# A change to a kernel

A Trainium2 kernel in raw Bass. Each change is traced through the code before it is run; then its result is given, and at the end why.

## The inputs

From the reference program:

~~~python
D_MODEL = 1024
BATCH = 1
SEQ = 128
DEPTH = 2
DEC_BATCH = 1
DEC_SEQ = 512
PAST_LEN = 128
F32 = jnp.float32
GRID_W = 64
POS_BASE = 10000.0
N_DIR = 2
N_EVEN = (DEPTH + 1) // 2
N_ODD = DEPTH // 2
N_MOD = 6
CHUNK = 64
SHORT_CONV = 3
NORM_EPS = 1e-6
A_HEAD_DIM = 128
A_WIDTH = D_MODEL // 2
A_HEADS = A_WIDTH // A_HEAD_DIM
A_FGATE_LO = 3.0
A_FGATE_HI = 6.0
A_COLS = (A_WIDTH, A_WIDTH, A_WIDTH, A_WIDTH, 2 * N_DIR * A_HEADS)
A_IN = sum(A_COLS)
B_HEAD_DIM = 64
B_WIDTH = D_MODEL // 2
B_HEADS = B_WIDTH // B_HEAD_DIM
B_DECAY_RANK = 64
B_AAA_RANK = 64
B_GATE_RANK = 128
B_DECAY_SCALE = 0.606531
B_W0_LO = -6.5
B_W0_HI = -1.5
B_LN_EPS = 64e-5
B_COLS = (B_WIDTH, B_WIDTH, B_WIDTH, N_DIR * B_DECAY_RANK, B_AAA_RANK, B_GATE_RANK)
B_IN = sum(B_COLS)
EVEN_IN = A_IN + B_IN
C_INNER = 2 * D_MODEL
C_HEAD_DIM = 64
C_HEADS = C_INNER // C_HEAD_DIM
C_GROUPS = 8
C_STATE = 128
C_BC = C_GROUPS * C_STATE
C_XBC = C_INNER + 2 * C_BC
ODD_IN = sum(ODD_COLS)
~~~

The reference program's inputs, by name, type and shape:

~~~text
x_prompt: float32 [1, 128, 1024]
x_sample: float32 [1, 512, 1024]
state_mlstm_c: float32 [1, 1, 2, 4, 128, 128]
state_mlstm_n: float32 [1, 1, 2, 4, 128]
state_mlstm_m: float32 [1, 1, 2, 4]
state_rwkv: float32 [1, 1, 2, 8, 64, 64]
state_ssd: float32 [1, 1, 2, 32, 64, 128]
c: float32 [1, 1024]
c_ctx: float32 [1024]
mod_w: float32 [2, 1024, 6144]
mod_b: float32 [2, 6144]
norm_w: float32 [2, 2, 1024]
ffn_w_in: float32 [2, 1024, 5632]
ffn_w_out: float32 [2, 2816, 1024]
ev_w_in: float32 [1, 1024, 3920]
ev_a_conv_w: float32 [1, 3, 1024]
ev_a_conv_b: float32 [1, 1024]
ev_a_gate_b: float32 [1, 2, 2, 4]
ev_a_norm_w: float32 [1, 512]
ev_b_mu: float32 [1, 1856]
ev_b_w0: float32 [1, 2, 512]
ev_b_w_up: float32 [1, 2, 64, 512]
ev_b_a0: float32 [1, 512]
ev_b_a_up: float32 [1, 64, 512]
ev_b_g_up: float32 [1, 128, 512]
ev_b_k_k: float32 [1, 512]
ev_b_k_a: float32 [1, 512]
ev_b_u: float32 [1, 2, 512]
ev_b_ln_w: float32 [1, 512]
ev_b_ln_b: float32 [1, 512]
ev_w_out: float32 [1, 1024, 1024]
od_w_in: float32 [1, 1024, 6208]
od_conv_w: float32 [1, 3, 4096]
od_conv_b: float32 [1, 4096]
od_dt_bias: float32 [1, 2, 32]
od_a_log: float32 [1, 2, 32]
od_d: float32 [1, 32]
od_norm_w: float32 [1, 2048]
od_w_out: float32 [1, 2048, 1024]
final_norm_w: float32 [1024]
~~~

## The kernel

This version passes the check below. Parts that the changes do not touch are left out, as marked.

~~~python
from contextlib import ExitStack, contextmanager
import concourse.bass as bass
from concourse import mybir
ALU = mybir.AluOpType
ACT = mybir.ActivationFunctionType
AX_X = mybir.AxisListType.X
F32 = mybir.dt.float32
P = 128
DM = 1024
KD = DM // P
LATN, CTXN = 512, 128
T = LATN + CTXN
LAT, CTX = slice(0, LATN), slice(LATN, T)
PAD = 644
PLAT, PCTX = slice(1, 1 + LATN), slice(LATN + 2, LATN + 2 + CTXN)
NCH = T // P
CT = NCH - 1
# ... lines 18 to 26 left out
R64 = 64
def chunk(c):
    return slice(c * P, (c + 1) * P)
def pchunk(c):
    a = 1 + c * P if c < CT else PCTX.start
    return slice(a, a + P)
def p64(c):
    a = 1 + c * R64 if c < 8 else PCTX.start + (c - 8) * R64
# ... lines 35 to 41 stand in the diff
C_POSC = C_POSR + 4 * 8
NCONST = C_POSC + 4 * 64
V_MODB, V_NORM = 0, 96
V_CW, V_CB, V_AN, V_MU, V_W0, V_A0, V_KK, V_KA, V_U, V_LW, V_LB, V_FIN = (
    128, 152, 160, 164, 179, 187, 191, 195, 199, 207, 211, 215)
V_OCW, V_OCB = 256, 352
V_ONW, V_C, V_N = 384, 400, 416
NVT = 4
class Count:
    def __init__(self, eng, sem, n=0):
        self.eng, self.sem, self.n, self.turn = eng, sem, n, 0
    def next(self, by=1):
        self.n += by
        self.eng.wait_ge(self.sem, self.turn + self.n)
    def done(self, ins):
        ins.then_inc(self.sem, 1)
        self.next()
@contextmanager
def turns(eng, n, counts):
    start = [c.n for c, _ in counts]
# ... lines 62 to 71 left out
def _build(ctx, nc, a, outs):
    V, A, E = nc.vector, nc.scalar, nc.tensor
    def sb(name, shape):
        return ctx.enter_context(nc.sbuf_tensor(name, shape, F32))
    def sem(name):
        return ctx.enter_context(nc.semaphore(name))
    const = sb("const", [P, NCONST])
# ... lines 79 to 85 stand in the diff
    posr = const[:, C_POSR:C_POSC].rearrange("p (f r) -> p f r", f=4)
    posc = const[:, C_POSC:NCONST].rearrange("p (f r) -> p f r", f=4)
    vec = sb("vec", [P, NVT * P])
    mod = sb("mod", [P, 96, 2])
    x = sb("x", [P, KD, T])
    ring = sb("ring", [P, 4, KD, P])
    amp = sb("amp", [P, KD, 2])
    rstd = sb("rstd", [P, T])
# ... lines 94 to 100 stand in the diff
        n = 1
        for s in shape:
            n *= s
        v = arena[:, top[0]:top[0] + n]
        top[0] += n
        assert top[0] <= NAR, top[0]
        if len(shape) == 2:
            v = v.rearrange("p (a b) -> p a b", a=shape[0])
        elif len(shape) == 3:
            v = v.rearrange("p (a b c) -> p a b c", a=shape[0], b=shape[1])
        elif len(shape) == 4:
            v = v.rearrange("p (a b c d) -> p a b c d", a=shape[0], b=shape[1], c=shape[2])
        return v
    bank = ctx.enter_context(nc.psum_tensor("bank", [P, 8, 512], F32))
# ... lines 115 to 120 left out
    at_end = {e: sem(f"{e}_stage_end") for e in ("pe", "act", "dve")}
# ... lines 122 to 124 left out
    la, lv = Count(None, act_chain), Count(None, dve_chain)
    def fence(me):
        eng = eng_of[me]
        eng.drain().then_inc(at_end[me], 1)
        stage_no[me] += 1
        for e in at_end:
            eng.wait_ge(at_end[e], stage_no[me])
    nloads = [0]
    def load(dst, src):
        eng_of["act"].dma_start(dst, src).then_inc(loaded, 16)
        nloads[0] += 1
    nstores = [0]
    def store(dst, src):
        eng_of["act"].dma_start(dst, src).then_inc(stored, 16)
        nstores[0] += 1
    stages = []
    unit0, out0 = [0], [0]
    def fetch(sp, s, q, src, kt, cols):
        sp.wait_ge(unit_done, q * 4 + s + 1)
        sp.dma_start(ring[:, s, 0:kt, 0:cols], src).then_inc(w_ready[s], 16)
    def unit(s, q, pr, v, rhs, kt, m=P, first=True, last=True):
# ... lines 146 to 149 left out
        for k in range(kt):
            st, en = first and k == 0, last and k == kt - 1
            E.matmul(pair[pr][0:m, 0:LATN], ring[:, s, k, 0:m], rhs[:, k, LAT], start=st, stop=en)
            mm = E.matmul(pair[pr][0:m, LATN:T], ring[:, s, k, 0:m], rhs[:, k, CTX], start=st, stop=en)
# ... lines 154 to 156 left out
    def stage_load():
# ... lines 158 to 162 left out
        def act(act):
            load(const[:, :], a["consts"])
            act.wait_ge(c_s, 1)
            def put(row, src, n):
                t, r = row // P, row % P
                load(rows[r:r + n, t, :], src)
# ... lines 169 to 196 left out
            for e in range(2):
                A.activation(dsk[64 * e:64 * e + 64, :], d_all[64 * e:64 * e + 64, e::2], ACT.Copy)
# ... lines 199 to 201 left out
        def dve(dve):
# ... lines 203 to 205 left out
            lv.done(V.memset(rstd[:, :], 0.0))
            for f in range(KD):
                pr = pairs[f % 2]
                dve.wait_ge(x_s, f + 1)
                if f < 4:
                    pos = posr[:, f, :].unsqueeze(2).to_broadcast([P, 8, 64])
# ... lines 212 to 229 left out
    def stage_mod():
# ... lines 231 to 250 left out
        def act(act):
            with turns(act, 12, []) as i:
                for o in range(2):
                    act.wait_ge(unit_done, i * 8 + (u0 + 4 * o + 4 + 4))
                    A.activation(mod[:, bass.ds(i * 8 + 4 * o, 4), :], pair[o][:, 0:8].rearrange("p (n s) -> p n s", s=2),
                                 ACT.Copy).then_inc(psum_free[o], 1)
# ... lines 257 to 264 left out
    def stage_norm(src, dst, kt, scale_at, weight, shift_at, name):
        sq_s, ss_s, m_s, rt_s, h_s = (sem(f"{name}_{n}") for n in ("squares", "sum", "mean", "root", "scaled"))
        sq = dst if kt == KD else take(2, T)
        ring2 = 0 if kt == KD else 2
        def act(act):
            for k in range(kt):
                if ring2 and k >= 2:
                    act.wait_ge(ss_s, k - 1)
                A.activation(sq[:, k % 2 if ring2 else k, :], src[:, k, :], ACT.Square).then_inc(sq_s, 1)
# ... lines 274 to 282 left out
        def pe(pe):
            for k in range(kt):
                pe.wait_ge(sq_s, k + 1)
# ... lines 286 to 288 left out
        def dve(dve):
# ... lines 290 to 297 left out
            for k in range(kt):
                if scale_at is not None:
                    for s, c in ((1, LAT), (0, CTX)):
                        ins = V.scalar_tensor_tensor(dst[:, k, c], src[:, k, c], amp[:, k, s:s + 1], rstd[:, c],
                                                     ALU.mult, ALU.mult)
                else:
                    ins = V.scalar_tensor_tensor(dst[:, k, :], src[:, k, :], weight[:, k:k + 1], rstd[:, :],
                                                 ALU.mult, ALU.mult)
                ins.then_inc(h_s, 1)
        return pe, act, dve
    def stage_even_in(h, qk, vo, pb, gates):
# ... lines 309 to 333 left out
        def act(act):
            q = u0 // 4
            def evac(i, q, s, tile, dst, padded):
                unit_wait(act, i + q, s)
                if padded:
                    A.activation(dst[:, tile, PLAT], pair[s % 2][:, LAT], ACT.Copy)
                    A.activation(dst[:, tile, PCTX], pair[s % 2][:, CTX], ACT.Copy).then_inc(psum_free[s % 2], 1)
                else:
                    A.activation(dst[:, tile, :], pair[s % 2][:, 0:T], ACT.Copy).then_inc(psum_free[s % 2], 1)
# ... lines 343 to 356 left out
            A.activation(pb[0:64, 14, PCTX], pair[0][0:64, CTX], ACT.Copy).then_inc(psum_free[0], 1)
            unit_wait(act, q, 3)
            A.activation(gates[0:16, :], pair[1][0:16, 0:T], ACT.Copy).then_inc(psum_free[1], 1)
# ... lines 360 to 397 left out
    def stage_mlstm(qk, vo, gates, ha, out_c, out_n, out_m):
# ... lines 399 to 406 left out
        ml, ms, me, dec, sc, wcol, tt = (take(2, NCH, 4) for _ in range(7))
# ... lines 408 to 426 left out
        def act(act):
# ... lines 428 to 435 left out
            for n, (c, d, k) in enumerate(order):
# ... lines 437 to 442 left out
                A.activation(fl(em), bank[:, 1, :], ACT.Exp, scale=-1.0).then_inc(q_s, 1)
                A.activation(fl(ee), fl(tmp), ACT.Exp, scale=-1.0).then_inc(e_s, 1)
# ... lines 445 to 520 left out
        def dve(dve):
# ... lines 522 to 561 left out
            lv.done(V.tensor_tensor(f2(dec), f2(tt), f2(me), ALU.subtract))
            lv.done(V.tensor_tensor(f2(sc), f2(ml), f2(me), ALU.subtract))
            lv.done(V.tensor_tensor(f2(wcol), f2(ecol), f2(ml), ALU.subtract))
# ... lines 565 to 573 left out
            for c in range(NCH):
                for n, buf in enumerate((ktok, vtok)):
# ... lines 576 to 582 left out
            for n, (c, d, k) in enumerate(order):
                lv.done(V.tensor_tensor(kw[:, :, :], ktok[:, c, :, :], wcol[:, d, c, :].unsqueeze(2).to_broadcast([P, 4, P]),
# ... lines 585 to 589 left out
                for h in range(4):
                    ins = V.tensor_scalar(tmp[:, h, :], bank[:, 0, h * P:(h + 1) * P], acol[:, d, c, h:h + 1], 0.0,
                                          ALU.subtract, ALU.max)
                ins.then_inc(rd_s, 1)
# ... lines 594 to 596 left out
                lv.done(V.tensor_tensor(ee[:, :, :], ee[:, :, :], mask[d].unsqueeze(1).to_broadcast([P, 4, P]), ALU.mult))
# ... lines 598 to 613 left out
                b4 = lambda v: v[:, d, c, :].unsqueeze(2).to_broadcast([P, 4, P + 1])
                for hh in range(2):
                    lv.done(V.tensor_tensor(ctmp[:, 2 * hh:2 * hh + 2, :],
                                            bank[:, 5 + hh, 0:2 * (P + 1)].rearrange("p (h t) -> p h t", h=2),
                                            sc[:, d, c, 2 * hh:2 * hh + 2].unsqueeze(2).to_broadcast([P, 2, P + 1]), ALU.mult))
# ... lines 619 to 632 left out
    def seen_first(order):
        out, seen = set(), set()
        for c, d, _ in order:
# ... lines 636 to 639 left out
    def stage_head_norm(y, onesm, n, eps, weight, bias, name, finish):
        s_s, x_s, v_s, r_s = (sem(f"{name}_{k}") for k in ("sum", "centred", "var", "root"))
        sq, rs = take(T), take(T)
# ... lines 643 to 657 left out
        def dve(dve):
            for j in range(4):
                t = y[:, j, :]
                dve.wait_ge(s_s, j + 1)
                lv.done(V.scalar_tensor_tensor(t, pairs[0][:, 0:T], -1.0 / n, t, ALU.mult, ALU.add))
# ... lines 663 to 665 left out
                lv.done(V.tensor_scalar(rs, pairs[1][:, 0:T], 1.0 / n, eps, ALU.mult, ALU.add))
                dve.sem_inc(x_s, 1)
                dve.wait_ge(r_s, j + 1)
                lv.done(V.reciprocal(rs, rs))
                lv.done(V.scalar_tensor_tensor(t, t, weight[:, j:j + 1], rs, ALU.mult, ALU.mult))
                if bias is not None:
                    lv.done(V.tensor_scalar(t, t, bias[:, j:j + 1], None, ALU.add))
                finish(dve, j)
# ... lines 674 to 680 stand in the diff
        pad2 = ((LAT, PLAT), (CTX, PCTX))
        def act(act):
            act.dma_start(wup, a["ev_b_w_up"][0].rearrange("d r n -> (d r) n")).then_inc(l_s, 16)
            act.dma_start(aup[0:64, :], a["ev_b_a_up"][0]).then_inc(l_s, 16)
            A.activation(pb[:, 12, 1:643], pb[:, 12, 1:643], ACT.Tanh)
            A.activation(pb[:, 13, 1:643], pb[:, 13, 1:643], ACT.Sigmoid).then_inc(t_s, 1)
            n = 0
            for j in range(4):
                for kind in range(3):
                    act.wait_ge(p_s, n + 1)
                    src = pair[n % 2][:, 0:T]
                    if kind == 0:
                        ins = A.activation(av[:, j, :], src, ACT.Sigmoid, bias=col(V_A0 + j))
                    else:
                        ins = A.activation(ld[:, kind - 1, j, :], src, ACT.Sigmoid, bias=col(V_W0 + 4 * (kind - 1) + j))
                    ins.then_inc(c_s, 1)
# ... lines 697 to 700 left out
        def pe(pe):
# ... lines 702 to 704 left out
            for j in range(4):
                for kind in range(3):
# ... lines 707 to 709 left out
                    r = (pb[0:64, 14], pb[0:64, 12], pb[64:128, 12])[kind]
# ... lines 711 to 719 left out
        def dve(dve):
            for j in range(4):
                for c, pc in pad2:
                    lv.done(V.tensor_scalar(kk[:, j, c], pb[:, 4 + j, pc], col(V_KK + j), None, ALU.mult))
                lv.done(V.tensor_tensor(tmp[:, 0, :], kk[:, j, :], kk[:, j, :], ALU.mult))
                dve.sem_inc(n_s, 1)
                dve.wait_ge(p_s, 12 + j + 1)
                lv.done(V.tensor_copy(tmp[:, 1, :], pairs[2][:, 0:T]))
# ... lines 728 to 731 left out
                lv.done(V.tensor_tensor(kk[:, j, :], kk[:, j, :], tmp[:, 1, :], ALU.mult))
            dve.wait_ge(c_s, 12)
            for j in range(4):
                lv.done(V.tensor_scalar(tmp[:, 0, :], av[:, j, :], -1.0, col(V_KA + j), ALU.add, ALU.mult))
                for c, pc in pad2:
                    lv.done(V.scalar_tensor_tensor(pb[:, 4 + j, pc], tmp[:, 0, c], 1.0, pb[:, 4 + j, pc],
                                                   ALU.add, ALU.mult))
                lv.done(V.tensor_tensor(av[:, j, :], av[:, j, :], kk[:, j, :], ALU.mult))
                for d in range(2):
                    lv.done(V.tensor_scalar(ld[:, d, j, :], ld[:, d, j, :], -DECAY, None, ALU.mult))
                    lv.done(V.tensor_tensor_scan(cum[:, d, j, :], rst, ld[:, d, j, :], 0.0, ALU.mult, ALU.add))
                c64 = lambda v: v[:, 1, j, :].rearrange("p (c t) -> p c t", t=R64)
                end = c64(cum)[:, :, R64 - 1:R64]
# ... lines 745 to 763 stand in the diff
        two = lambda name: [sem(f"rw_{name}_{d}") for d in "fb"]
# ... lines 765 to 771 stand in the diff
        flat = lambda v: v.rearrange("p j t -> p (j t)")
        steps = [(8, 9)] + [(9, 8)] + [(k, 7 - k) for k in range(8)]
        def gcol(d, j):
            return bank[:, 4 * d + j // 2, (j % 2) * 192:(j % 2) * 192 + 192]
        def vcol(d, j):
# ... lines 777 to 782 stand in the diff
                    mm = E.matmul(out[h, j, :], lhs[h, j, :], rhs[h, j, :], start=True, stop=True)
            return mm
        def act(act):
            for dd in range(2):
                for e in range(2):
                    act.dma_start(sin[e * 64:e * 64 + 64, dd], a["state_rwkv"][0, 0, dd].rearrange(
# ... lines 789 to 795 stand in the diff
                exps(0, d)
            for n in range(len(steps)):
                for l in range(1, 6):
                    for d in range(2):
                        if l == 1 and n + 1 < len(steps):
                            act.wait_ge(x_s[d], n + 1)
# ... lines 802 to 807 stand in the diff
                        for e in range(2):
                            store(out_s[0, 0, dd].rearrange("(j e) v k -> e v j k", e=2)[e],
                                  U[e * 64:e * 64 + 64, dd])
                    act.wait_ge(stored, 16 * nstores[0])
                    act.sem_inc(ld_s, 1)
        def pe(pe):
            pe.wait_ge(ld_s, 64)
            for d in range(2):
                for h in hp:
                    for j in js:
                        mm = E.matmul(wb[d][h, j, :], sin[h, d, j, :], i64[h, :], start=True, stop=True)
            mm.then_inc(io_s, 1)
            for n, cc in enumerate(steps):
                more = 1 if n > 1 else 0
                for d in range(2):
                    if n == 0:
                        pe.wait_ge(sc_s[d], 1)
                    pe.wait_ge(x_s[d], n + 1)
                    for h in hp:
                        for j in js:
                            E.matmul(vcol(d, j)[h], pb[h, 8 + j, p64(cc[d])], i64[h, :], start=True, stop=True)
# ... lines 829 to 852 stand in the diff
                            E.matmul(wb[d][h, j, :], pri[h, d, j, 0:64], S[h, d, j, :], start=True, stop=False)
                            mm = E.matmul(wb[d][h, j, :], gk[h, d, j, 0:64], vt[h, d, j, :], start=False, stop=True)
# ... lines 855 to 861 stand in the diff
                        for j in js:
                            o = xb[d][h, 0, j, :]
                            E.matmul(o, gk[h, d, j, 128:192], vt[h, d, j, :], start=True, stop=False)
                            E.matmul(o, gb[h, d, j, 128:192], U[h, d, j, :], start=False, stop=True)
                            o = xb[d][h, 1, j, :]
                            E.matmul(o, S[h, d, j, :], pri[h, d, j, 64:128], start=True, stop=False)
                            E.matmul(o, vt[h, d, j, :], gk[h, d, j, 64:128], start=False, stop=False)
                            mm = E.matmul(o, U[h, d, j, :], gb[h, d, j, 64:128], start=False, stop=True)
                    mm.then_inc(sq_s[d], 1)
                if n == 1:
                    for d in range(2):
                        pe.wait_ge(sc_s[d], 4 * n + 5)
                        for h in hp:
                            for j in js:
                                mm = E.matmul(wb[d][h, j, :], S[h, d, j, :], i64[h, :], start=True, stop=True)
                    mm.then_inc(io_s, 1)
        def dve(dve):
            dve.wait_ge(io_s, 1)
            sav = rwkv_saved
            for d in range(2):
# ... lines 882 to 887 stand in the diff
            def factors(n, d):
                c = steps[n][d]
# ... lines 890 to 896 stand in the diff
                V.tensor_copy(dend[:, d, :].unsqueeze(2), e2[:, d, :, e:e + 1]).then_inc(x_s[d], 1)
            def grams(dst, d, v):
                for half in range(2):
                    src = bank[:, d * 4 + half, 0:384].rearrange("p (j m t) -> p j m t", j=2, m=3)
                    V.tensor_tensor(dst[:, d, 2 * half:2 * half + 2, 0:128].rearrange("p j (m t) -> p j m t", m=2),
                                    src[:, :, 0:2, :], mk[:, d, :, :].unsqueeze(1).to_broadcast([P, 2, 2, R64]), ALU.mult)
                    if v:
                        V.tensor_copy(vt[:, d, 2 * half:2 * half + 2, :],
# ... lines 905 to 913 stand in the diff
                for d in range(2):
# ... lines 915 to 941 stand in the diff
                for d in range(2):
                    dve.wait_ge(sq_s[d], 3 * n + 2)
                    V.tensor_scalar(U[:, d], wb[d], -1.0, None, ALU.mult).then_inc(sc_s[d], 1)
                for d in range(2):
                    dve.wait_ge(sq_s[d], 3 * n + 3)
                    if n == 1:
                        dve.wait_ge(sc_s[d], 4 * n + 3)
                    lv.done(V.tensor_tensor(S[:, d], S[:, d], xb[d][:, 0], ALU.add))
                    V.tensor_tensor(S[:, d], S[:, d], dend[:, d, :].unsqueeze(2).to_broadcast([P, 4, R64]),
                                    ALU.mult).then_inc(sc_s[d], 1)
                    t = slice(cc[d] * R64, cc[d] * R64 + R64)
                    if cc[d] in seen:
                        V.tensor_tensor(y[:, :, t], y[:, :, t], xb[d][:, 1], ALU.add).then_inc(sc_s[d], 1)
                    else:
                        V.tensor_copy(y[:, :, t], xb[d][:, 1]).then_inc(sc_s[d], 1)
                        seen.add(cc[d])
                    if n + 1 < len(steps):
                        dve.wait_ge(sc_s[d], 4 * n + 5 + (1 if n > 1 else 0))
                        factors(n + 1, d)
                if n == 1:
                    dve.wait_ge(io_s, 2)
                    for d in range(2):
                        lv.done(V.tensor_copy(U[:, d], wb[d]))
# ... lines 965 to 971 stand in the diff
        l_s, t_s, p_s, d_s = (sem(f"ro_{k}") for k in ("weights", "products_in", "products", "read"))
        def act(act):
            act.dma_start(gup, a["ev_b_g_up"][0]).then_inc(l_s, 16)
        def pe(pe):
            pe.wait_ge(l_s, 16)
            for j in range(4):
# ... lines 978 to 980 left out
                for c, pc in ((LAT, PLAT), (CTX, PCTX)):
                    E.matmul(pairs[0][:, c], blk, tmp[:, j % 2, pc], start=True, stop=True)
                    mm = E.matmul(pairs[1][:, c], gup[:, j * P:(j + 1) * P], pb[:, 13, pc], start=True, stop=True)
                mm.then_inc(p_s, 1)
        def dve(dve):
            lv.done(V.tensor_tensor(u, vec[:, V_U:V_U + 4], vec[:, V_U + 4:V_U + 8], ALU.add))
            for j in range(4):
                w = tmp[:, j % 2, 1:643]
                lv.done(V.tensor_scalar(w, pb[:, j, 1:643], u[:, j:j + 1], None, ALU.mult))
                lv.done(V.tensor_tensor(w, w, pb[:, 4 + j, 1:643], ALU.mult))
                dve.sem_inc(t_s, 1)
                dve.wait_ge(p_s, j + 1)
                for c, pc in ((LAT, PLAT), (CTX, PCTX)):
                    lv.done(V.tensor_tensor(t2[:, c], pb[:, 8 + j, pc], pairs[0][:, c], ALU.mult))
                lv.done(V.tensor_tensor(y[:, j, :], y[:, j, :], t2, ALU.add))
                lv.done(V.tensor_tensor(y[:, j, :], y[:, j, :], pairs[1][:, 0:T], ALU.mult))
                dve.sem_inc(d_s, 1)
        return pe, act, dve
    def stage_out(rhs, w, split, gate_at):
# ... lines 1000 to 1006 left out
        def fetches(sp):
            with sp.Fori(0, 8 // per) as i:
                for n in range(nu):
                    o, m = n // len(split), n % len(split)
                    fetch(sp, n % 4, i * (nu // 4) + (u0 // 4 + n // 4),
# ... lines 1012 to 1018 left out
        def dve(dve):
            with turns(dve, 8 // per, []) as i:
                for o in range(per):
                    n = o * len(split) + len(split) - 1
                    unit_wait(dve, i * (nu // 4) + (u0 // 4 + n // 4), n % 4)
                    for s, c in ((1, LAT), (0, CTX)):
                        xt = x[:, bass.ds(i * per + o, 1), c].rearrange("p o t -> p (o t)")
                        g = mod[:, bass.ds(i * per + (gate_at + o), 1), s:s + 1].rearrange("p o t -> p (o t)")
                        ins = V.scalar_tensor_tensor(xt, pair[o % 2][:, c], g, xt, ALU.mult, ALU.add)
                    ins.then_inc(psum_free[o % 2], 1)
        return pe, (lambda act: None), dve, fetches
    def stage_ffn_in(h, hid, w, name):
        gs = take(2, T)
# ... lines 1032 to 1036 left out
        def fetches(sp):
            with sp.Fori(0, KF // 2) as i:
                for s in range(4):
                    fetch(sp, s, i + u0 // 4, wv[:, :, bass.ds(i * (2 * P) + ((s // 2) * P + (s % 2) * FFN), P)], KD, P)
# ... lines 1041 to 1044 left out
        def act(act):
            with turns(act, KF // 2, []) as i:
                for m in range(2):
                    unit_wait(act, i + u0 // 4, 2 * m)
                    act.wait_ge(f_s, i * 2 + (m + 1))
                    A.activation(gs[:, m, :], pair[0][:, 0:T], ACT.Silu).then_inc(psum_free[0], 1)
                    act.drain().then_inc(g_s, 1)
        def dve(dve):
            dve.sem_inc(f_s, 2)
            with turns(dve, KF // 2, []) as i:
                for m in range(2):
# ... lines 1056 to 1058 left out
                    V.tensor_tensor(t, gs[:, m, :], pair[1][:, 0:T], ALU.mult).then_inc(psum_free[1], 1)
# ... lines 1060 to 1071 left out
    def stage_dt(h, dtc, cumc, dece, cdec, scratch):
        wd = take(KD, 64)
        r = take(6, T)
        crow = take(T)
        dac = take(NCH, 64)
        tot = take(NCH, 64)
        l_s, p_s, v_s, e_s = (sem(f"dt_{k}") for k in ("weights", "products", "steps", "exp"))
        def act(act):
            act.dma_start(wd[:, :, :], a["od_w_in"][0].rearrange("(k p) n -> p k n", p=P)[:, :, 6144:6208]).then_inc(l_s, 16)
            A.activation(small[0:64, 11:12], small[0:64, 2:3], ACT.Exp)
            act.wait_ge(v_s, 1)
            A.activation(r[0:64, 1, :], r[0:64, 1, :], ACT.Exp, scale=-1.0).then_inc(e_s, 1)
# ... lines 1084 to 1086 left out
            A.activation(dece[:, :, :], dece[:, :, :], ACT.Exp)
            A.activation(cdec[:, :, :], tot[:, :, :], ACT.Exp)
            act.wait_ge(l_s, 32)
        def pe(pe):
# ... lines 1091 to 1101 left out
            for c in range(NCH):
                for d, tri in enumerate((upper, lower)):
# ... lines 1104 to 1109 left out
        def dve(dve):
            R = lambda n: r[0:64, n, :]
            dve.wait_ge(p_s, 1)
            lv.done(V.tensor_scalar(R(0), pairs[0][0:64, 0:T], small[0:64, 1:2], None, ALU.add))
# ... lines 1114 to 1127 left out
            lv.done(V.tensor_copy(crow[0:64, :], pairs[2][0:64, 0:T]))
# ... lines 1129 to 1132 left out
            lv.done(V.tensor_tensor(dece[:, :, :], tot[:, :, :], cumc[:, :, :], ALU.subtract))
            dve.sem_inc(v_s, 1)
        return pe, act, dve
    def stage_ssd(h, yb, dtc, cumc, dece, cdec, scratch, dsk, out_s):
        raw = take(4, PAD)
        tmp = take(2, PAD)
        zb = [take(2, T) for _ in range(2)]
        xc = [take(4, T) for _ in range(2)]
        xt = take(NCH, 3 * P)
        cumb = [take(4, P) for _ in range(4)]
        ee, cw = ([take(4, P) for _ in range(2)] for _ in range(2))
# ... lines 1144 to 1150 stand in the diff
             "step_done", "state_turned", "state_copied", "cb", "cb_copied", "final_state", "final_turned",
             "final_copied", "state_out", "gated"))
        ci_s = [sem(f"ssd_cum_in{n}") for n in range(4)]
        u0, v0 = unit0[0], out0[0]
        unit0[0] += 48
# ... lines 1156 to 1170 left out
        def at(g, k, c=0):
            i, b = g
            return k * b + c if i is None else i * (2 * k) + (k * b + c)
# ... lines 1174 to 1178 left out
        def q_of(g, m):
            n = 6 * g[1] + m
            return n // 4 + u0 // 4 if g[0] is None else g[0] * 3 + (n // 4 + u0 // 4)
        def fetches(sp):
            def group(g):
                for m in range(6):
                    b, st = cols[m]
                    fetch(sp, slot_of(g, m), q_of(g, m), w[:, :, bass.ds(at(g, st, b), P)], KD, P)
            group((None, 0))
            with sp.Fori(0, 3) as i:
# ... lines 1189 to 1200 left out
        def act(act):
            cs_d = scratch.rearrange("(d g h) t -> d g h t", d=2, g=NG)
            st_d = a["state_ssd"][0, 0].rearrange("d (g a e) p n -> d g (e p) a n", g=NG, a=2)
            so_d = out_s[0, 0].rearrange("d (g a e) p n -> d g (e p) a n", g=NG, a=2)
# ... lines 1205 to 1210 left out
            def load_state(g):
                for d in range(2):
                    act.dma_start(sin[:, d, :, :], st_d[d, bass.ds(at(g, 1), 1), :, :, :].rearrange("g q a n -> q (g a) n")
                                  ).then_inc(si_s, 16)
            def evac(g, m):
                n = 6 * g[1] + m
                unit_wait(act, q_of(g, m), slot_of(g, m))
                src, free = pair[n % 2], psum_free[n % 2]
                if m >= 4:
                    A.activation(zb[par(g)][:, m - 4, :], src[:, 0:T], ACT.Silu).then_inc(free, 1)
                    return
                A.activation(raw[:, m, PLAT], src[:, LAT], ACT.Copy)
                A.activation(raw[:, m, PCTX], src[:, CTX], ACT.Copy).then_inc(free, 1)
# ... lines 1224 to 1240 left out
            def exps(g, n, more):
# ... lines 1242 to 1245 left out
                A.activation(ee[k % 2][:, :, :], ee[k % 2][:, :, :], ACT.Exp)
                A.activation(cw[k % 2][:, :, :], cumb[k % 4][:, :, :], ACT.Exp).then_inc(ex_s, 1)
# ... lines 1248 to 1251 left out
            def body(g, more):
                exps(g, 0, more)
                for n in range(NS):
                    if n + 1 < NS:
                        exps(g, n + 1, more)
                    if n == 3 and more:
                        act.wait_ge(sc_s, at(g, 1, 1))
                        load_state(nxt(g))
                    if n == 5:
                        act.wait_ge(ft_s, at(g, 1, 1))
                        act.wait_ge(so_s, at(g, 32, 32))
                        A.activation(so.rearrange("p d a n -> p (d a n)"), bank[:, 7, :], ACT.Copy).then_inc(fc_s, 1)
                        act.wait_ge(fc_s, at(g, 1, 2))
                        for dd in range(2):
                            act.dma_start(so_d[dd, bass.ds(at(g, 1), 1), :, :, :].rearrange("g q a n -> q (g a) n"),
                                          so[:, dd, :, :]).then_inc(so_s, 16)
# ... lines 1268 to 1277 left out
        def pe(pe):
            def half(g, m, hh):
# ... lines 1280 to 1285 left out
                for k in range(4 * hh, 4 * hh + 4):
                    st, en = k == 0, k == KD - 1
# ... lines 1288 to 1341 left out
        def dve(dve):
# ... lines 1343 to 1352 left out
            def prepare(g, n):
                c, d = order[n]
                k = 10 * g[1] + n
                dve.wait_ge(ci_s[k % 4], (k // 4 + 1) * 16 if g[0] is None else g[0] * 80 + (k // 4 + 1) * 16)
                for hh in range(4):
                    sc1 = cumc[:, c, bass.ds(at(g, 4, 32 * d + hh), 1)]
                    ins = V.tensor_scalar(ee[k % 2][:, hh, :], cumb[k % 4][:, hh, :], sc1, 0.0, ALU.subtract, ALU.min)
                ins.then_inc(ar_s, 1)
                x4 = xt[:, c, 0:256].rearrange("p (h q) -> p h q", h=4)
                b64 = lambda v: hs(v, g, c, d).unsqueeze(2).to_broadcast([P, 4, 64])
                lv.done(V.tensor_tensor(dx[k % 2][:, :, :], x4, b64(dtc), ALU.mult))
                V.tensor_tensor(dxw[k % 2][:, :, :], dx[k % 2][:, :, :], b64(dece), ALU.mult)
            def weights(g, n):
# ... lines 1366 to 1368 left out
                V.tensor_tensor(ee[k % 2][:, :, :], ee[k % 2][:, :, :],
                                cbm[:, d, c, :].unsqueeze(1).to_broadcast([P, 4, P]), ALU.mult)
                V.tensor_tensor(cw[k % 2][:, :, :], cw[k % 2][:, :, :],
                                xc[par(g)][:, 3, chunk(c)].unsqueeze(1).to_broadcast([P, 4, P]), ALU.mult).then_inc(wt_s, 1)
            def finish(g, n):
# ... lines 1374 to 1377 left out
                if n >= 2:
                    lv.done(V.tensor_tensor(Sd, Sd, hs(cdec, g, c, d).unsqueeze(2).to_broadcast([P, 4, 64]), ALU.mult))
                for t in range(2):
                    yt = yb[:, bass.ds(at(g, 2, t), 1), chunk(c)].rearrange("p o t -> p (o t)")
# ... lines 1382 to 1394 left out
            def head():
                for c in (slice(0, 1), slice(LATN + 1, LATN + 2), slice(PCTX.stop, PAD)):
# ... lines 1397 to 1401 left out
            def body(g, more):
                dve.wait_ge(st_s, at(g, 1, 1))
                V.tensor_copy(S.rearrange("p d q -> p (d q)"), bank[:, 7, :]).then_inc(sc_s, 1)
# ... lines 1405 to 1410 left out
                for d in range(2):
                    mask = (upper, lower)[d]
                    V.tensor_tensor(cbm[:, d, 0:CT, :], bank[:, 6, :].rearrange("p (c t) -> p c t", c=CT),
                                    mask.unsqueeze(1).to_broadcast([P, CT, P]), ALU.mult)
                    ins = V.tensor_tensor(cbm[:, d, CT, :], bank[:, 4, 0:P], mask, ALU.mult)
                ins.then_inc(cc_s, 1)
# ... lines 1417 to 1424 left out
                for t in range(2):
                    yt = yb[:, bass.ds(at(g, 2, t), 1), :].rearrange("p o t -> p (o t)")
# ... lines 1427 to 1452 left out
    out_p, out_x, out_c, out_n, out_m, out_r, out_s = outs
    scratch = nc.dram_tensor("cumulative_decays", (64, T), F32, kind="Internal").ap()
    def region(*parts):
        mark = top[0]
        for make in parts:
            top[0] = mark
            stages.append(make())
        top[0] = mark
    region(stage_load)
    region(stage_mod)
    cat = take(KD, T)
    base = top[0]
    nw = lambda l, n: vec[:, V_NORM + 16 * l + 8 * n:V_NORM + 16 * l + 8 * n + 8]
    region(lambda: stage_norm(x, cat, KD, 8, nw(0, 0), 0, "n1"))
    pb = take(15, PAD)
    after_pb = top[0]
    qk, vo, gates = take(8, PAD), take(8, T), take(T)
    region(lambda: stage_even_in(cat, qk, vo, pb, gates),
           lambda: stage_conv(qk, vo, pb),
           lambda: stage_mlstm(qk, vo, gates, cat[:, 0:4, :], out_c, out_n, out_m),
# ... lines 1473 to 1482 stand in the diff
           lambda: stage_rwkv_out(pb, yb))
    region(lambda: stage_out(cat, a["ev_w_out"][0], (8,), 16))
    def ffn(l):
        top[0] = base
        region(lambda: stage_norm(x, cat, KD, 48 * l + 32, nw(l, 1), 48 * l + 24, f"f{l}"))
        hid = take(KF, T)
        region(lambda: stage_ffn_in(cat, hid, a["ffn_w_in"][l], f"ffn{l}"),
# ... lines 1490 to 1492 left out
    region(lambda: stage_norm(x, cat, KD, 48 + 8, nw(1, 0), 48, "n3"))
    yc = take(KC, T)
    dtc, cumc, dece, cdec = (take(NCH, 64) for _ in range(4))
    region(lambda: stage_dt(cat, dtc, cumc, dece, cdec, scratch),
           lambda: stage_ssd(cat, yc, dtc, cumc, dece, cdec, scratch, dsk, out_s))
    region(lambda: stage_norm(yc, yc, KC, None, vec[:, V_ONW:V_ONW + KC], None, "n4"),
           lambda: stage_out(yc, a["od_w_out"][0], (8, 8), 48 + 16))
    top[0] = base
    ffn(1)
    region(lambda: stage_norm(x, cat, KD, None, vec[:, V_FIN:V_FIN + KD], None, "n5"),
           lambda: stage_store(cat, out_p, out_x))
    block = ctx.enter_context(nc.Block())
# ... lines 1505 to 1511 stand in the diff
        eng_of["act"] = la.eng = act
        for st in stages:
            st[1](act)
            fence("act")
    @block.vector
    def _(dve):
        eng_of["dve"] = lv.eng = dve
# ... lines 1519 to 1524 stand in the diff
        pe.sem_inc(unit_done, 4)
        for p in range(2):
            pe.sem_inc(psum_free[p], 1)
        for st in stages:
            st[0](pe)
            fence("pe")
# ... lines 1531 to 1541 left out
def _constants():
# ... lines 1543 to 1546 left out
    c[:, C_ONE:C_ONE + P] = 1
    c[:, C_UP:C_UP + P] = i[:, None] <= i[None, :]
    c[:, C_LO:C_LO + P] = i[:, None] >= i[None, :]
    c[:, C_BLK:C_BLK + P] = i[:, None] // 64 == i[None, :] // 64
    s, t = (i % 64)[:, None], np.arange(64)[None, :]
    for d in range(2):
# ... lines 1553 to 1560 stand in the diff
    c[:, C_RST:C_RST + T] = (np.arange(T) % 64 != 0)[None]
    nf = DM // 4
    freq = np.exp(-np.log(10000.0).astype(np.float32) * np.arange(nf, dtype=np.float32) / nf)
    for f in range(8):
        fr = freq[(f % 2) * P:(f % 2 + 1) * P][:, None]
        fn = np.sin if f % 4 < 2 else np.cos
# ... lines 1567 to 1571 left out
def kernel(**inputs):
# ... lines 1573 to 1583 left out
    for i, (shape, dtype) in enumerate(_OUTS):
        dt = _mybir.dt.from_np(_np.dtype(dtype))
        outs.append(nc.dram_tensor(f"out_{i}_dram", shape, dt, kind="ExternalOutput").ap())
# ... lines 1587 to 1589 left out
~~~

## The check

Each version is built for the chip and then run in the instruction-level simulator with its race detector on. The run must end, and the outputs must be finite and agree with the reference within bounds. A version can fail by a data race, a semaphore race, a deadlock, NaN or inf, wrong values, a read of memory that it has not written, or a refusal by the build. The simulator fills memory that was never written with NaN and refuses most reads of bytes that still belong to an earlier tile. The race detector takes semaphore waits and drains, with what follows from them, as order. Queue order serves between TensorE's matmuls and transposes, except in the row-tile case below; on another engine it does not order a compute instruction's write after an earlier compute instruction's read, whatever the distance. It also counts as data races, when nothing orders them, two engines on one PSUM bank and 32-partition quadrant, reads included; two matmuls from different row tiles of one tiling mode into one bank and quadrant; and two Pool instructions in which different Q7 cores both read or both write the same 16 partitions, the cores being counted from each operand's start partition. A wait on an engine's compute instruction covers its earlier compute instructions. Most reads of SBUF or PSUM bytes last written under another tensor's name are refused, padding included.

## Change 1, to the kernel above

~~~diff
--- before.py
+++ after.py
@@ -35,7 +35,7 @@
     return slice(a, a + R64)
 C_ID, C_ONE, C_UP, C_LO, C_BLK = 0, 128, 256, 384, 512
 C_LVL = 640
-C_MK = C_LVL + 2 * 6 * 64
+C_MK = C_LVL + 2 * 6 * 128
 C_I64 = C_MK + 2 * 2 * 64
 C_RST = C_I64 + 64
 C_POSR = C_RST + T
@@ -79,7 +79,7 @@
     ident, ones = const[:, C_ID:C_ID + P], const[:, C_ONE:C_ONE + P]
     upper, lower = const[:, C_UP:C_UP + P], const[:, C_LO:C_LO + P]
     blk = const[:, C_BLK:C_BLK + P]
-    lvl = const[:, C_LVL:C_MK].rearrange("p (d l t) -> p d l t", d=2, l=6)
+    lvl = const[:, C_LVL:C_MK].rearrange("p (d l e t) -> p d l e t", d=2, l=6, e=2)
     mk = const[:, C_MK:C_I64].rearrange("p (d m t) -> p d m t", d=2, m=2)
     i64 = const[:, C_I64:C_RST]
     rst = const[:, C_RST:C_POSR]
@@ -94,7 +94,7 @@
     small = sb("small", [P, 16])
     cs_T = sb("cs_T", [P, KD, 2])
     dsk = sb("dsk", [P, KC])
-    NAR = 39000
+    NAR = 38300
     arena = sb("arena", [P, NAR])
     top = [0]
     def take(*shape):
@@ -674,7 +674,8 @@
         return pe, act, dve
     def finish_mlstm(ha, vo):
         return lambda dve, j: lv.done(V.tensor_tensor(ha[:, j, :], ha[:, j, :], vo[:, 4 + j, :], ALU.mult))
-    def stage_rwkv_in(pb, kk, av, ld, cum):
+    def stage_rwkv_in(pb, kk, av, cum):
+        ld = take(2, 4, T)
         wup, aup = take(512), take(512)
         tmp = take(2, T)
         p_s, c_s, n_s, t_s, l_s = (sem(f"ri_{k}") for k in ("products", "copied", "norm", "exp", "weights"))
@@ -745,19 +746,18 @@
                 lv.done(V.tensor_copy(tmp[:, 0, 0:10].unsqueeze(2), end))
                 lv.done(V.tensor_tensor(cum[:, 1, j, :], ld[:, 1, j, :], cum[:, 1, j, :], ALU.subtract))
                 lv.done(V.tensor_tensor(c64(cum), c64(cum), tmp[:, 0, 0:10].unsqueeze(2).to_broadcast([P, 10, R64]), ALU.add))
-                for d in range(2):
-                    lv.done(V.tensor_tensor(ld[:, d, j, :], cum[:, d, j, :], ld[:, d, j, :], ALU.subtract))
         return pe, act, dve
-    def stage_rwkv(pb, kk, av, ex, cum, y, out_s):
+    def stage_rwkv(pb, kk, av, cum, y, out_s):
         pri = take(2, 4, 3 * R64)
         bb, kb = take(2, 4, R64), take(2, 4, R64)
         e4 = lambda v: v.rearrange("p (d j t) -> p d j t", d=2, j=4)
-        e1, e2, e3 = e4(pb[:, 12, 0:512]), e4(pb[:, 14, 0:512]), e4(rstd[:, 0:512])
+        e2, e3 = e4(pb[:, 12, 0:512]), e4(pb[:, 14, 0:512])
         gb, gk = take(2, 4, 3 * R64), take(2, 4, 3 * R64)
         vt = take(2, 4, R64)
-        et = take(2, 4, R64)
-        M, MT, W = (take(2, 4, R64) for _ in range(3))
-        Z, U = W, et
+        M, MT, W, U = (take(2, 4, R64) for _ in range(4))
+        Z = W
+        et = [take(2, 4, P) for _ in range(2)]
+        MTd, Wd = take(2, 4, P), take(2, 4, P)
         S = take(2, 4, R64)
         dend = take(2, 4)
         sin = pri[:, :, :, 0:R64]
@@ -765,7 +765,8 @@
         ex_s, x_s = two("exp"), two("factors")
         g_s, gc_s, lw_s, lc_s, sq_s, sc_s = (two(k) for k in (
             "grams", "grams_copied", "level", "level_copied", "seq", "seq_copied"))
-        wc_s = two("w_copied")
+        lx_s, lw5_s = two("m_w"), two("inverse_done")
+        wc_s, et_s = two("w_copied"), two("level_blocks")
         ld_s, io_s = sem("rw_state_in"), sem("rw_state_turned")
         hp = (slice(0, 64), slice(64, 128))
         js = range(4)
@@ -777,6 +778,13 @@
             return bank[:, 4 * d + j // 2, 384 + (j % 2) * 64:384 + (j % 2) * 64 + 64]
         wb = [bank[:, 4 * d + 2, 0:256].rearrange("p (j t) -> p j t", j=4) for d in range(2)]
         xb = [bank[:, 4 * d + 3, :].rearrange("p (m j t) -> p m j t", m=2, j=4) for d in range(2)]
+        hd = (slice(0, 64), slice(64, 128))
+        def products2(out, lhs, rhs):
+            for j in js:
+                mm = E.matmul(out[:, j, :], lhs[:, j, :], rhs[:, j, :], start=True, stop=True)
+            return mm
+        def gT(d):
+            return xb[d][:, 1]
         def products(out, lhs, rhs):
             for h in hp:
                 for j in js:
@@ -789,7 +797,6 @@
                         "(j e) v k -> e v j k", e=2)[e]).then_inc(ld_s, 16)
             def exps(n, d):
                 t = slice(steps[n][d] * R64, steps[n][d] * R64 + R64)
-                A.activation(e1[:, d], ex[:, d, :, t], ACT.Exp)
                 A.activation(e2[:, d], cum[:, d, :, t], ACT.Exp)
                 A.activation(e3[:, d], cum[:, d, :, t], ACT.Exp, scale=-1.0).then_inc(ex_s[d], 1)
             for d in range(2):
@@ -802,6 +809,9 @@
                             exps(n + 1, d)
                         act.wait_ge(lw_s[d], 11 * n + 2 * l)
                         A.activation(W[:, d], wb[d], ACT.Copy).then_inc(wc_s[d], 1)
+                        for e in range(2):
+                            ins = A.activation(Wd[hp[e], d, :, hd[e]], wb[d][hp[e]], ACT.Copy)
+                        ins.then_inc(wc_s[d], 1)
                 if n == 1:
                     for dd in range(2):
                         act.wait_ge(sc_s[dd], 4 * 2 + 2)
@@ -829,24 +839,30 @@
                             mm = E.matmul(gcol(d, j)[h], bb[h, d, j, :], pri[h, d, j, :], start=True, stop=True)
                     mm.then_inc(g_s[d], 1)
                 for d in range(2):
-                    pe.wait_ge(lc_s[d], 12 * n + 1)
-                    products(wb[d], et[:, d], M[:, d]).then_inc(lw_s[d], 1)
+                    pe.wait_ge(et_s[d], 6 * n + 1)
                     pe.wait_ge(gc_s[d], 2 * n + 1)
+                    products2(wb[d], et[0][:, d], M[:, d]).then_inc(lw_s[d], 1)
                     for h in hp:
                         for j in js:
                             mm = E.matmul(gcol(d, j)[h], kb[h, d, j, :], pri[h, d, j, :], start=True, stop=True)
                     mm.then_inc(g_s[d], 1)
                 for l in range(1, 6):
                     for d in range(2):
-                        pe.wait_ge(lc_s[d], 12 * n + 2 * l)
-                        products(wb[d], et[:, d], M[:, d]).then_inc(lw_s[d], 1)
+                        pe.wait_ge(et_s[d], 6 * n + l + 1)
+                        pe.wait_ge(lc_s[d], 10 * n + 2 * l - 1)
+                        products2(wb[d], et[l % 2][:, d], M[:, d]).then_inc(lw_s[d], 1)
                     for d in range(2):
-                        pe.wait_ge(wc_s[d], 5 * n + l)
                         if l < 5:
-                            products(xb[d][:, 0], MT[:, d], W[:, d])
-                        products(xb[d][:, 1], W[:, d], MT[:, d]).then_inc(lw_s[d], 1)
+                            pe.wait_ge(wc_s[d], 10 * n + 2 * l - 1)
+                            pe.wait_ge(lc_s[d], 10 * n + 2 * l)
+                            products2(xb[d][:, 0], MTd[:, d], W[:, d]).then_inc(lx_s[d], 1)
+                    for d in range(2):
+                        pe.wait_ge(wc_s[d], 10 * n + 2 * l)
+                        if l == 5:
+                            pe.wait_ge(lc_s[d], 10 * n + 2 * l)
+                        products2(gT(d), Wd[:, d], MT[:, d]).then_inc(lw_s[d], 1)
                 for d in range(2):
-                    pe.wait_ge(lc_s[d], 12 * n + 12)
+                    pe.wait_ge(lw5_s[d], n + 1)
                     pe.wait_ge(gc_s[d], 2 * n + 2)
                     for h in hp:
                         for j in js:
@@ -855,7 +871,7 @@
                     mm.then_inc(sq_s[d], 1)
                 for d in range(2):
                     pe.wait_ge(sc_s[d], 4 * n + 2 + more)
-                    products(wb[d], MT[:, d], Z[:, d]).then_inc(sq_s[d], 1)
+                    products2(wb[d], MTd[:, d], Z[:, d]).then_inc(sq_s[d], 1)
                 for d in range(2):
                     pe.wait_ge(sc_s[d], 4 * n + 3 + more)
                     for h in hp:
@@ -882,6 +898,8 @@
                 lv.done(V.tensor_copy(sav[:, d], wb[d]))
                 lv.done(V.memset(flat(S[:, d]), 0.0))
                 lv.done(V.tensor_copy(pri[:, d, :, 128:192], i64.unsqueeze(1).to_broadcast([P, 4, R64])))
+                lv.done(V.memset(MTd[:, d], 0.0))
+                lv.done(V.memset(Wd[:, d], 0.0))
                 dve.sem_inc(sc_s[d], 1)
             seen = set()
             ib = i64.unsqueeze(1).to_broadcast([P, 4, R64])
@@ -890,7 +908,11 @@
                 t, tp = slice(c * R64, c * R64 + R64), p64(c)
                 e = R64 - 1 if d == 0 else 0
                 dve.wait_ge(ex_s[d], n + 1)
-                V.tensor_tensor(pri[:, d, :, 0:64], e1[:, d], kk[:, :, t], ALU.mult)
+                lo, hi, edge = ((0, 63, 0), (1, 64, 63))[d]
+                sh = 1 - lo
+                V.tensor_tensor(pri[:, d, :, sh:sh + 63], e2[:, d, :, lo:hi], kk[:, :, t.start + sh:t.start + sh + 63],
+                                ALU.mult)
+                V.tensor_copy(pri[:, d, :, edge:edge + 1], kk[:, :, t.start + edge:t.start + edge + 1])
                 V.tensor_tensor(bb[:, d], e3[:, d], av[:, :, t], ALU.mult)
                 V.tensor_tensor(pri[:, d, :, 64:128], e2[:, d], pb[:, 0:4, tp], ALU.mult)
                 V.tensor_tensor(kb[:, d], e3[:, d], pb[:, 4:8, tp], ALU.mult)
@@ -905,9 +927,14 @@
                                       bank[:, d * 4 + half, 384:512].rearrange("p (j t) -> p j t", j=2))
                     ins = V.tensor_copy(dst[:, d, 2 * half:2 * half + 2, 128:192], src[:, :, 2, :])
                 return ins
-            def level(d, l):
-                return V.tensor_tensor(et[:, d], gb[:, d, :, 0:64],
-                                       lvl[:, d, l, :].unsqueeze(1).to_broadcast([P, 4, R64]), ALU.mult)
+            def transposed(d, src, op):
+                for e in range(2):
+                    o = MTd[hp[e], d, :, hd[e]]
+                    if op is None:
+                        ins = V.tensor_copy(o, src[hp[e]])
+                    else:
+                        ins = V.tensor_tensor(o, o, src[hp[e]], op)
+                return ins
             for d in range(2):
                 factors(0, d)
             for n, cc in enumerate(steps):
@@ -915,27 +942,32 @@
                     dve.wait_ge(g_s[d], 2 * n + 1)
                     V.tensor_copy(M[:, d], ib)
                     grams(gb, d, True).then_inc(gc_s[d], 1)
-                    dve.wait_ge(gc_s[d], 2 * n + 1)
-                    level(d, 0).then_inc(lc_s[d], 1)
-                    dve.wait_ge(lc_s[d], 12 * n + 1)
-                    lv.done(V.tensor_tensor(MT[:, d], M[:, d], et[:, d], ALU.subtract))
                 for d in range(2):
+                    dve.wait_ge(et_s[d], 6 * n + 1)
+                    for e in range(2):
+                        lv.done(V.tensor_tensor(MT[hp[e], d], M[hp[e], d], et[0][hp[e], d, :, hd[e]], ALU.subtract))
+                    lv.done(transposed(d, MT[:, d], None))
                     dve.wait_ge(lw_s[d], 11 * n + 1)
-                    V.tensor_tensor(M[:, d], M[:, d], wb[d], ALU.subtract)
-                    level(d, 1).then_inc(lc_s[d], 1)
+                    V.tensor_tensor(M[:, d], M[:, d], wb[d], ALU.subtract).then_inc(lc_s[d], 1)
+                    dve.sem_inc(lc_s[d], 1)
                 for d in range(2):
                     dve.wait_ge(g_s[d], 2 * n + 2)
                     grams(gk, d, False).then_inc(gc_s[d], 1)
                 for l in range(1, 6):
                     for d in range(2):
+                        if l < 5:
+                            dve.wait_ge(lx_s[d], 4 * n + l)
+                            dve.wait_ge(lc_s[d], 10 * n + 2 * l)
+                            V.tensor_tensor(M[:, d], M[:, d], xb[d][:, 0], ALU.subtract).then_inc(lc_s[d], 1)
+                    for d in range(2):
                         dve.wait_ge(lw_s[d], 11 * n + 2 * l + 1)
-                        dve.wait_ge(lc_s[d], 12 * n + 2 * l)
                         if l < 5:
-                            V.tensor_tensor(M[:, d], M[:, d], xb[d][:, 0], ALU.subtract)
-                            V.tensor_tensor(MT[:, d], MT[:, d], xb[d][:, 1], ALU.subtract).then_inc(lc_s[d], 1)
-                            level(d, l + 1).then_inc(lc_s[d], 1)
+                            V.tensor_tensor(MT[:, d], MT[:, d], gT(d), ALU.subtract)
+                        ins = transposed(d, gT(d), ALU.subtract)
+                        if l < 5:
+                            ins.then_inc(lc_s[d], 1)
                         else:
-                            V.tensor_tensor(MT[:, d], MT[:, d], xb[d][:, 1], ALU.subtract).then_inc(lc_s[d], 2)
+                            ins.then_inc(lw5_s[d], 1)
                 for d in range(2):
                     dve.wait_ge(sq_s[d], 3 * n + 1)
                     V.tensor_copy(Z[:, d], wb[d]).then_inc(sc_s[d], 1)
@@ -965,7 +997,22 @@
                         lv.done(V.tensor_copy(S[:, d], sav[:, d]))
                         dve.sem_inc(sc_s[d], 1)
                     dve.wait_ge(ld_s, 65)
-        return pe, act, dve
+        def pool(pool):
+            for d in range(2):
+                pool.wait_ge(sc_s[d], 1)
+            for n in range(len(steps)):
+                for l in range(6):
+                    for d in range(2):
+                        pool.wait_ge(gc_s[d], 2 * n + 1)
+                        if l == 2:
+                            pool.wait_ge(lc_s[d], 10 * n + 2)
+                        if l > 2:
+                            pool.wait_ge(lw_s[d], 11 * n + 2 * (l - 2))
+                        nc.gpsimd.tensor_tensor(et[l % 2][:, d].rearrange("p j (e t) -> p j e t", e=2),
+                                                gb[:, d, :, 0:64].unsqueeze(2).to_broadcast([P, 4, 2, R64]),
+                                                lvl[:, d, l].unsqueeze(1).to_broadcast([P, 4, 2, R64]), ALU.mult
+                                                ).then_inc(et_s[d], 1)
+        return pe, act, dve, (lambda sp: None), pool
     rwkv_saved = sb("rwkv_saved", [P, 2, 4, R64])
     def stage_rwkv_out(pb, y):
         gup, u, tmp, t2 = take(512), take(4), take(2, PAD), take(T)
@@ -1144,7 +1191,8 @@
         dx, dxw = ([take(4, 64) for _ in range(2)] for _ in range(2))
         cbm = take(2, NCH, P)
         S, sfin = take(2, 256), take(2, 256)
-        sin, so = take(2, 2, P), take(2, 2, P)
+        sin = take(2, 2, P)
+        so = rstd[:, 0:4 * P].rearrange("p (d e n) -> p d e n", d=2, e=2)
         (si_s, rw_s, cv_s, sl_s, tu_s, tc_s, ar_s, ex_s, wt_s, pr_s, us_s, st_s, sc_s, cb_s, cc_s, sf_s, ft_s, fc_s,
          so_s, z_s) = (sem(f"ssd_{n}") for n in (
              "state_in", "raw", "convolved", "silu", "turned", "turned_copied", "arg", "exp", "weighted", "products",
@@ -1473,10 +1521,10 @@
            lambda: stage_head_norm(cat[:, 0:4, :], ones, P, EPS, vec[:, V_AN:V_AN + 4], None, "ha",
                                    finish_mlstm(cat[:, 0:4, :], vo)))
     top[0] = after_pb
-    kk, av, ld, cum = take(4, T), take(4, T), take(2, 4, T), take(2, 4, T)
+    kk, av, cum = take(4, T), take(4, T), take(2, 4, T)
     yb = cat[:, 4:8, :]
-    region(lambda: stage_rwkv_in(pb, kk, av, ld, cum),
-           lambda: stage_rwkv(pb, kk, av, ld, cum, yb, out_r))
+    region(lambda: stage_rwkv_in(pb, kk, av, cum),
+           lambda: stage_rwkv(pb, kk, av, cum, yb, out_r))
     top[0] = after_pb
     region(lambda: stage_head_norm(yb, blk, 64, LN_EPS, vec[:, V_LW:V_LW + 4], vec[:, V_LB:V_LB + 4], "hb",
                                    lambda dve, j: None),
@@ -1505,7 +1553,7 @@
     @block.sync
     def _(sp):
         for st in stages:
-            if len(st) == 4:
+            if len(st) > 3:
                 st[3](sp)
     @block.scalar
     def _(act):
@@ -1519,6 +1567,13 @@
         for st in stages:
             st[2](dve)
             fence("dve")
+    @block.gpsimd
+    def _(pool):
+        for n, st in enumerate(stages):
+            if len(st) > 4:
+                for e in at_end:
+                    pool.wait_ge(at_end[e], n)
+                st[4](pool)
     @block.tensor
     def _(pe):
         eng_of["pe"] = pe
@@ -1553,8 +1608,9 @@
         ss, tt = (s, t) if d == 0 else (63 - s, 63 - t)
         for l in range(6):
             b = 2 ** l
-            at = C_LVL + (d * 6 + l) * 64
-            c[:, at:at + 64] = (tt // b == ss // b + 1) & ((tt // b) % 2 == 1)
+            at = C_LVL + (d * 6 + l) * 128
+            for e in range(2):
+                c[e * 64:e * 64 + 64, at + e * 64:at + e * 64 + 64] = ((tt // b == ss // b + 1) & ((tt // b) % 2 == 1))[e * 64:e * 64 + 64]
         c[:, C_MK + d * 128:C_MK + d * 128 + 64] = ss < tt
         c[:, C_MK + d * 128 + 64:C_MK + d * 128 + 128] = ss <= tt
     c[:, C_I64:C_I64 + 64] = s == t
~~~

### Trace

1. The diff, in order.
   - Constants: `C_MK` moves by 768 floats. `lvl` gains an axis `e`.
   - `NAR` goes from 39000 to 38300.
   - `stage_rwkv_in` takes `ld` inside the stage and drops the `ld = cum - ld` pass.
   - `stage_rwkv` drops `e1` and makes `U` its own buffer. It adds `et` (two of [2,4,128]), `MTd`, `Wd`, and the semaphores `lx_s`, `lw5_s`, `et_s`.
   - `products2` uses 128 rows. `gT(d)` is `xb[d][:, 1]`.
   - ACT drops the `e1` exponent and adds copies into `Wd`.
   - PE has a new level loop: `wb` in bank 4d+2, `xb[d][:,0]` and `gT(d)` in bank 4d+3.
   - DVE: memsets of `MTd` and `Wd`, shifted `factors`, `transposed`, a new level loop.
   - A Pool program writes `et`. `so` in the SSD stage moves into `rstd`. The block and `_constants` follow.

2. Space. The `sb` tensors in floats: const 3424, vec 512, mod 192, x 5120, ring 4096, amp 16, rstd 640, small 16, cs_T 16, dsk 16, arena 38300, rwkv_saved 512. That is 52860 floats, or 211440 bytes, against about 208 KiB = 212992 in the Trainium skill's SBUF page. It fits.
   The arena in `stage_rwkv`: cat 5120 + pb 9660 + kk, av, cum 10240 = 25020. Added are pri 1536, bb/kb 1024, gb/gk 3072, vt 512, M/MT/W/U 2048, et 2048, MTd/Wd 2048, S 512, dend 8, giving 37828, below 38300.
   The SSD stage: 5120 + 10240 + 1280 = 16640, plus 21400 for its printed takes, gives 38040. It fits only because `so` left the arena.

3. Are the zero halves of the block-diagonal operands written? `lv.done(V.memset(MTd[:, d], 0.0))` and the one for `Wd` precede `dve.sem_inc(sc_s[d], 1)`. ACT writes `Wd` after `lw_s`, PE's first level product waits for `et_s`, and Pool starts with `pool.wait_ge(sc_s[d], 1)`. Closed. `et` is written whole, with zeros from `lvl`, whose off-blocks are not set by the `e` loop.

4. Pool reuse of `et`. For l=2 it rewrites `et[0]`, last read by PE level 0 and by the DVE `MT` subtract; `lc_s >= 10n+2` follows both. For l=3 it waits for `lw_s` 11n+2, the level 1 product; l=4 waits for 11n+4 and l=5 for 11n+6. For the next n, `gc_s >= 2n+3` follows DVE's wait on a later PE gram. The operands are in SBUF, start at partition 0 and have three free dims, legal for Pool. Closed by those waits.

5. Counts per step. `lw_s`: 1 + 2*5 = 11. `wc_s`: 2*5 = 10. `lx_s`: 4. `lc_s`: 2 at level 0 and 2 at each of levels 1 to 4, so 10. `et_s`: 6. `lw5_s`: 1.
   For n=0, l=1, PE asks `lc_s` 1 then 2; at l=3 it asks 5 then 6; at l=5 it asks 9 then 10. All are reached, and no cycle shows. DVE waits `lx_s` 1, which PE posts after `wc_s` 1 and `lc_s` 2.

6. Is `dve.sem_inc(lc_s[d], 1)` right after `V.tensor_tensor(M...).then_inc(lc_s[d], 1)` safe? Elsewhere in the printed lines, a `sem_inc` that publishes data follows an `lv.done`; here nothing waits for the subtract. The PSUM page of the Trainium skill says that an increment by a sequencer instruction may fire while the prior engine instruction is in flight. Then PE's wait for 10n+1 could be met by the wrong increment, and PE would read an unfinished `M`. Waits for 10n+2 need both. Whether the check sees `sem_inc` as ordered behind the subtract is not settled by the printed lines, so this stays a possible fault.

7. Bank 4d+3 in the level loop. PE at n=0, l=1 issues `products2(xb[d][:, 0], MTd[:, d], W[:, d]).then_inc(lx_s[d], 1)` for both d. It then runs the second loop: `pe.wait_ge(wc_s[d], 10 * n + 2 * l)` and `products2(gT(d), Wd[:, d], MT[:, d])`. Since `xb[d]` is `bank[:, 4*d+3, :]` split over m, `xb[d][:,0]` is columns 0-255 and `gT(d)` is columns 256-511 of one bank: bank 3 for d=0, bank 7 for d=1.
   DVE meanwhile runs `dve.wait_ge(lx_s[d], 4 * n + l)` and `V.tensor_tensor(M[:, d], M[:, d], xb[d][:, 0], ALU.subtract).then_inc(lc_s[d], 1)`, reading bank 4d+3 on all partitions.
   Does anything hold PE's `gT` write until that read ends? The read posts `lc_s` = 10n+2l+1. PE's wait before `gT` for l<5 is only `wc_s` 10n+2l, here 2. That comes from ACT's `Wd` copies, which depend on `lw_s` 11n+2l and not on DVE's subtract. PE's earlier `lc_s` wait was 10n+2l, here 2, one short of 3. The `lc_s` wait in the second loop is under `if l == 5`, where no `xb[d][:, 0]` product runs.
   PE's next wait that covers the read is `lc_s` 10n+2(l+1)-1 = 3 at l=2, after `gT` is issued.

8. Does timing or another path order step 7? For d=0, `lx_s[0]` is posted before PE works on d=1, so DVE's read may start and end first, but that is not an order. For d=1 the `gT(0)` products lie between, again with no wait. The old code issued both `xb` products before its single increment, so DVE read the bank only after both; splitting that increment removed the order. The PSUM page of the Trainium skill has a TensorE write and a VectorE read of one bank and quadrant collide even at disjoint columns. The pair recurs for both d, l=1 to 4 and every n.

9. Remaining places. `wb` is rewritten at l+1 after PE's `wc_s` 10n+2l, so ACT's reads are done. `MT`/`MTd` updates wait for `lw_s` 11n+2l+1, past PE's reads of both. `pri` for d=0 takes columns 1-63 from `e2[0:63]` and column 0 from `kk`; d=1 mirrors this. Dropping `ex` is thus correct arithmetic. `so` in `rstd` is not read by another printed SSD line.

10. Weighing. The bank conflict of step 7 exists on every schedule, since no wait orders the two accesses, and it is first present at step n=0, l=1. The bare `sem_inc` of step 6 comes slightly earlier but depends on how the increment is treated. The forecast is a data race on PSUM bank 4d+3 between TensorE's `gT` product and VectorE's read of `xb[d][:, 0]`.

Verdict before the run: it fails with a data race (chance of passing: 7 in 100).

### Result

The version failed with a semaphore race.

~~~text
SemaphoreRace: PE (I-10110) waits for semaphore $165 rw_level_copied_f >= 1, which can be met by DVE (I-3867) (incremented it to 1) and also by DVE (I-3868) (incremented it to 2): on hardware the wait may pass after either.
~~~

## Trying a fix

Step 6 found this fault. Waiter I-10110 is PE's `lc_s[0]` wait for 1 at n=0, l=1; I-3867 is the `M` subtract (to 1) and I-3868 the bare `sem_inc` (to 2). The subtract must carry both counts. Step 7's unordered bank read, the next fault, also needs a PE wait.

~~~diff
--- before.py
+++ after.py
@@ -859,6 +859,5 @@
                     for d in range(2):
                         pe.wait_ge(wc_s[d], 10 * n + 2 * l)
-                        if l == 5:
-                            pe.wait_ge(lc_s[d], 10 * n + 2 * l)
+                        pe.wait_ge(lc_s[d], 10 * n + min(2 * l + 1, 10))
                         products2(gT(d), Wd[:, d], MT[:, d]).then_inc(lw_s[d], 1)
                 for d in range(2):
@@ -949,6 +948,5 @@
                     lv.done(transposed(d, MT[:, d], None))
                     dve.wait_ge(lw_s[d], 11 * n + 1)
-                    V.tensor_tensor(M[:, d], M[:, d], wb[d], ALU.subtract).then_inc(lc_s[d], 1)
-                    dve.sem_inc(lc_s[d], 1)
+                    V.tensor_tensor(M[:, d], M[:, d], wb[d], ALU.subtract).then_inc(lc_s[d], 2)
                 for d in range(2):
                     dve.wait_ge(g_s[d], 2 * n + 2)
~~~

One completion raises `lc_s` by 2, so every total stays and no early increment can meet the wait. Before `gT`, PE waits for 10n+2l+1, the `M` subtract that read bank 4d+3; at l=5 it still waits for 10n+10. DVE reaches each count after `lx_s`, which PE posts for both d first, so no cycle arises. Space is unchanged. The remaining risk is a hidden fault in left-out lines, such as the last read of `so` in `rstd`. Chance of passing: 84 in 100.

The patched version passed the check.

The pass confirms that the two hunks together satisfy the check; neither was run alone, and nothing was run on a chip. They cure both the count and the bank order. Given up is the overlap of `gT` with DVE's `M` subtract.

"The subtract must carry both counts" is too strong: PE could instead wait for 10n+2 at level 1, a value that, as step 6 notes, needs both increments. Nor does step 7's pair need a PE wait: posting `lx_s` only after the `gT` product would hold DVE's read behind both products, as the old code's single increment did. Neither alternative was run.

## Why change 1 failed

The message applies this rule: an increment that a wait does not count but that can also meet it must be ordered after the wait, or after the increments that it counts. PE's wait for 1 counts the subtract's increment, and the bare `sem_inc` is ordered after neither. Before the change, level 1 was signalled by `level(d, 1).then_inc(lc_s[d], 1)`, an engine instruction behind the subtract, and PE waited there for `12 * n + 2 * l`.

For step 7's pair the rule is the check's own: two engines on one PSUM bank and quadrant need an order, reads included. No run reported that pair.

A chip would be exposed too: by the PSUM page that step 6 cites, a sequencer instruction waits only for dispatch of earlier ones, so its increment can fire while the engine instruction is in flight. No run on a chip showed that early increment; the page settles that it is possible.

The trace in hindsight. Step 6 found the pair, quoted both lines and saw that PE's wait for 10n+1 could be met by the wrong increment, then left it as "a possible fault". It took the printed text to leave open whether `sem_inc` follows the subtract. The check lists "a semaphore race" as a failure, and the PSUM page cited in that step denies the order. That was enough to forecast a semaphore race.

Step 10 noticed that this comes before the bank conflict, yet ranked the conflict first. Step 7's conflict holds on paper, but it was not reported, and no run had the count mended with the conflict left in. The patched version keeps `gT(d)` in bank 4d+3 and makes PE wait for DVE's read before it. The space sums of step 2 and the counts of step 5 hold.

To carry over. When a bare `sem_inc` follows an engine instruction's `then_inc` on the same semaphore with no wait or explicit drain between, look for a consumer that waits for the first of the two values: either increment may satisfy it. Settle that before ranking faults met later.
